# A change to a kernel

A Trainium2 kernel in raw Bass. Each change is traced through the code before it is run; then its result is given, and at the end why.

## The inputs

From the reference program:

~~~python
D_MODEL = 1024
BATCH = 1
SEQ = 1024
DEPTH = 1
DEC_BATCH = 8
DEC_SEQ = 16
PAST_LEN = 512
CHUNK = 64
RET_HEADS = 4
RET_DK = D_MODEL // RET_HEADS
RET_DV = D_MODEL // RET_HEADS
HG_DK = 128
HG_HEADS = D_MODEL // HG_DK
HG_DV = D_MODEL // HG_HEADS
HG_BLOCK = 16
D_FF = 4 * D_MODEL
ROPE_BASE = 10000.0
EPS = 1e-6
RET_QK = RET_HEADS * RET_DK
RET_V = RET_HEADS * RET_DV
HG_QK = HG_HEADS * HG_DK
HG_V = HG_HEADS * HG_DV
IN_SIZES = (RET_QK, RET_QK, RET_V, RET_V, HG_QK, HG_QK, HG_V, HG_V, D_MODEL, D_MODEL)
D_IN = RET_QK * 2 + RET_V * 2 + HG_QK * 2 + HG_V * 2 + D_MODEL * 2
kernel_name = 'retnet_hgrn2_gated_parallel_stream'
_drawn_inputs = setup_inputs
def setup_inputs(seed: int = 0) -> dict:
    key = jax.random.key(seed)
    ks = jax.random.split(key, 16)
    f32 = jnp.float32
    nrm = lambda k, shape, s: jax.random.normal(k, shape, f32) * s
    return {
        'x_prompt': nrm(ks[0], (BATCH, SEQ, D_MODEL), 1.0),
        'x_sample': nrm(ks[1], (DEC_BATCH, DEC_SEQ, D_MODEL), 1.0),
        'state_ret': nrm(ks[2], (DEPTH, DEC_BATCH, RET_HEADS, RET_DK, RET_DV), 0.5),
        'state_hgrn': nrm(ks[3], (DEPTH, DEC_BATCH, HG_HEADS, HG_DK, HG_DV), 0.5),
        'lb_logits': nrm(ks[4], (DEPTH + 1, HG_QK), 0.5),
        'w_in': nrm(ks[5], (DEPTH, D_MODEL, D_IN), D_MODEL ** -0.5),
        'w_a': nrm(ks[6], (DEPTH, RET_V, D_MODEL), RET_V ** -0.5),
        'w_b': nrm(ks[7], (DEPTH, HG_V, D_MODEL), HG_V ** -0.5),
        'w_out': nrm(ks[8], (DEPTH, D_MODEL, D_MODEL), D_MODEL ** -0.5),
        'w_up': nrm(ks[9], (DEPTH, D_MODEL, D_FF), D_MODEL ** -0.5),
        'w_down': nrm(ks[10], (DEPTH, D_FF, D_MODEL), D_FF ** -0.5),
        'g_pre_mix': 1.0 + nrm(ks[11], (DEPTH, D_MODEL), 0.05),
        'g_post_mix': 1.0 + nrm(ks[12], (DEPTH, D_MODEL), 0.05),
        'g_pre_ffn': 1.0 + nrm(ks[13], (DEPTH, D_MODEL), 0.05),
        'g_post_ffn': 1.0 + nrm(ks[14], (DEPTH, D_MODEL), 0.05),
    }
def setup_inputs(seed=0):
    import zlib
    import numpy as np
    out = dict(_drawn_inputs(seed))
    spreads = {}
    factors = {}
    for name, (base, spread) in spreads.items():
        noise = np.random.default_rng([zlib.crc32(name.encode()), seed]).standard_normal(out[name].shape)
        drawn = base * np.exp(spread * noise) if base else spread * noise
        out[name] = __import__('jax').numpy.asarray(drawn.astype(out[name].dtype))
    for name, factor in factors.items():
        out[name] = (out[name] * factor).astype(out[name].dtype)
    return out
~~~

## The kernel

This version passes the check below. Parts that the changes do not touch are left out, as marked.

~~~python
import concourse.bass as bass
from concourse import mybir
from contextlib import ExitStack
F32 = mybir.dt.float32
F32R = mybir.dt.float32r
U32 = mybir.dt.uint32
ALU = mybir.AluOpType
ACT = mybir.ActivationFunctionType
P = 128
D = 1024
KT = D // P
TP = 1024
NS, TS = 8, 16
T = TP + NS * TS
NT = T // P
NTP = TP // P
CH = T // 3
NC = 3
TPC = NT // NC
RH, RD = 4, 256
HH, HD = 8, 128
# ... lines 22 to 44 left out
def program(nc, a, o, scr):
    ctx = ExitStack()
    with ctx:
        def sem(name):
            return ctx.enter_context(nc.semaphore(name))
        def sb(name, shape, dt=F32, stack=ctx):
            return stack.enter_context(nc.sbuf_tensor(name, shape, dt))
# ... lines 52 to 57 left out
        WRAW = [sb(f"WRAW{i}", [P, 1024]) for i in range(2)]
        WHI = [sb(f"WHI{i}", [P, KT, P], F32R) for i in range(2)]
        WLO = [sb(f"WLO{i}", [P, KT, P], F32R) for i in range(2)]
        ident = sb("ident", [P, P])
        gcol = sb("gcol", [P, 2, KT])
        mhalf = sb("mhalf", [P, 1])
        LB = sb("LB", [P, 2, HH])
        LBM = sb("LBM", [P, HH])
        LBC = sb("LBC", [P, 2, HH])
        ssc = sb("ssc", [P, 2 * NT])
        msc = sb("msc", [P, 2 * NT])
        rsc = sb("rsc", [P, 2 * NT])
        dss, dms, drs = sb("dss", [P, 2 * NT]), sb("dms", [P, NT]), sb("drs", [P, NT])
# ... lines 71 to 76 stand in the diff
        TM = [sb(f"TM{i}", [P, 4, P], F32, p0) for i in range(2)]
        SQJ = sb("SQJ", [P, D], F32, p0)
        p0.close()
        pa = ExitStack()
        ZST = [sb(f"ZST{i}", [P, T], F32, pa) for i in range(2)]
        KVT = [sb(f"KVT{i}", [P, 2, 256], F32, pa) for i in range(2)]
        ATT = [sb(f"ATT{i}", [P, P], F32, pa) for i in range(2)]
        SQ = sb("SQ", [P, 2, CH], F32, pa)
        SG = sb("SG", [P, 2, CH], F32, pa)
        MS = sb("MS", [P, TPC], F32, pa)
        RST = sb("RST", [P, TPC], F32, pa)
        DG = sb("DG", [P, TPC, P], F32, pa)
        UB = sb("UB", [P, 2, CH], F32, pa)
# ... lines 90 to 96 stand in the diff
        KR = sb("KR", [P, 2, T], F32, pr)
        CS = sb("CS", [P, 2, T], F32, pr)
        RTMP = sb("RTMP", [P, 2, CH], F32, pr)
        PTMP = sb("PTMP", [P, 2, CH], F32, pr)
        ZQ = sb("ZQ", [P, 2, T], F32, pr)
        ZK = sb("ZK", [P, 2, T], F32, pr)
        ZG = [sb(f"ZG{i}", [P, 2, CH], F32, pr) for i in range(2)]
        QX = ZQ
        HC = sb("HC", [P, 4 * P + 12], F32, pr)
        XI = HC[:, 0:2 * P].rearrange("p (a n) -> p a n", a=2)
        DM = HC[:, 2 * P:4 * P].rearrange("p (a n) -> p a n", a=2)
        ZETA, G128, G16 = (HC[:, 4 * P + i:4 * P + i + 1] for i in range(3))
        SR = sb("SR", [P, 2, RD], F32, pr)
        S8B = sb("S8B", [P, 4, 2, RD], F32, pr)
        S8A = ZK[:, :, :].rearrange("p a t -> p (a t)")[:, 0:4 * 2 * RD].rearrange("p (b d e) -> p b d e", b=4, d=2)
        KZ8 = [sb(f"KZ8{i}", [P, RD], F32, pr) for i in range(2)]
        pr.close()
        ph = ExitStack()
        HZ = [sb(f"HZ{i}", [P, T], F32, ph) for i in range(4)]
        FG = HZ[1]
        KE = [sb(f"KE{i}", [P, LEV - 1, CH], F32, ph) for i in range(2)]
        UAX = [sb(f"UAX{i}", [P, CH], F32, ph) for i in range(2)]
        FT = sb("FT", [P, CH], F32, ph)
        KK, PP, RR = (sb(n, [P, T], F32, ph) for n in ("KK", "PP", "RR"))
        QP, KRH = (sb(n, [P, T], F32, ph) for n in ("QP", "KRH"))
        OH = QP
# ... lines 123 to 129 stand in the diff
        ph.close()
        pa.close()
        pb = ExitStack()
        MIX = sb("MIX", [P, KT, T], F32, pb)
        pb1 = ExitStack()
        UR1 = sb("UR1", [P, KT, T], F32, pb1)
        pb1.close()
        sb("hold_wo", [P, 2 * KT * D], F32, pb)
        MG = [sb(f"MG{i}", [P, T], F32, pb) for i in range(2)]
        pb.close()
        pd = ExitStack()
        sb("hold_mix", [P, KT, T], F32, pd)
        WOH, WOL = sb("WOH", [P, KT, D], F32R, pd), sb("WOL", [P, KT, D], F32R, pd)
# ... lines 143 to 170 left out
        class Heads:
            def __init__(self, k):
# ... lines 173 to 177 left out
                self.t_full, self.kv = sem(f"{k}_t_full"), sem(f"{k}_kv")
                self.sc, self.att = sem(f"{k}_sc"), sem(f"{k}_att")
                self.o_full, self.o_ev = sem(f"{k}_o_full"), sem(f"{k}_o_ev")
                self.st_full, self.st_ev = sem(f"{k}_st_full"), sem(f"{k}_st_ev")
                self.kz8 = sem(f"{k}_kz8")
                self.sq, self.rb, self.ms = sem(f"{k}_sq"), sem(f"{k}_rb"), sem(f"{k}_ms")
                self.sg, self.w_ok, self.u_ok = sem(f"{k}_sg"), sem(f"{k}_w_ok"), sem(f"{k}_u_ok")
# ... lines 185 to 187 left out
        R, H = Heads("r"), Heads("h")
# ... lines 189 to 210 left out
        def z_block(n):
            if n < 32:
                h, j = divmod(n, 8)
                return (j // 2) * D + h * RD + (j % 2) * P, n
            if n < 40:
                h, j = divmod(n - 32, 4)
                return (4 + j) * D + h * HD, n
            i, j = divmod(n - 40, HG_BLOCKS)
            if i < 6 and j < 4:
                return (4 + j) * D + (i + 2) * HD, 40 + 4 * i + j
# ... lines 221 to 248 left out
        def ret_mixed(e):
            e.wait_ge(R.att, 9 * RH + 1)
        def ret_done(e):
            e.wait_ge(R.u_st, 16 * 3 * RH + 16)
            e.wait_ge(R.sr_st, 16 * RH + 16)
            for s in R.s8_st:
                e.wait_ge(s, 32 * RH + 16)
        def hg_done(e):
            e.wait_ge(H.u_st, 16 * 3 * HH + 16)
            e.wait_ge(H.sr_st, 16 * HH + 16)
            e.wait_ge(H.s8_st[0], 16 * HH + 16)
# ... lines 260 to 263 left out
        def _(sp):
# ... lines 265 to 277 left out
            def rows(tt, dst, s):
# ... lines 279 to 281 left out
            def store_u(h, c):
                sp.wait_ge(H.u_ok, 3 * h + c + 2)
                sp.dma_start(us[KT + h, :, c * CH:(c + 1) * CH], UB[:, 0, :]).then_inc(H.u_st, 16)
            for tt in range(2):
                rows(tt, XR[tt], x_in[tt])
# ... lines 287 to 289 left out
            for tt in range(2, NT):
                rows(tt, XR[tt], x_in[tt])
# ... lines 292 to 298 left out
            sp.dma_start(RM[:, :], a["c_rows"]).then_inc(c_in2, 16)
# ... lines 300 to 305 left out
            for h in range(RH):
                for j in range(8):
# ... lines 308 to 310 left out
                    if j == 0:
                        z_stored(n - 1)
                        if h:
                            sp.wait_ge(R.o_ev, 9 * h + 1)
                            sp.wait_ge(R.u_ok, 3 * h + 1)
                            sp.wait_ge(R.st_ev, 16 * h + 1)
# ... lines 317 to 336 left out
                    for c in range(NC):
                        if j == (4, 5, 7)[c]:
# ... lines 339 to 342 left out
                            sp.dma_start(us[2 * h:2 * h + 2, :, c * CH:(c + 1) * CH].rearrange("e p t -> p e t"),
                                         UB[:, :, :]).then_inc(R.u_st, 16)
                sp.wait_ge(R.st_ev, 16 * h + 9)
                sp.dma_start(o["ret_p"][0, 0, h].rearrange("(d p) e -> p d e", p=P), SR[:, :, :]).then_inc(R.sr_st, 16)
                sp.wait_ge(R.st_ev, 16 * h + 17)
                for g, t8 in enumerate((S8A, S8B[:, :, :, :])):
# ... lines 349 to 354 left out
            def load_ua():
# ... lines 356 to 360 left out
                for c in (1, 2):
                    cs = slice(c * CH, (c + 1) * CH)
# ... lines 363 to 368 left out
            for h in range(HH):
                for j in range(HG_BLOCKS):
# ... lines 371 to 381 left out
                    if j == HG_BLOCKS - 1:
                        sp.wait_ge(H.att, 9 * h + 10)
                        if h < HH - 1:
# ... lines 385 to 391 left out
                sp.wait_ge(H.st_ev, 16 * h + 9)
                sp.dma_start(o["hg_p"][0, 0, h], SH[:, :]).then_inc(H.sr_st, 16)
                sp.wait_ge(H.st_ev, 16 * h + 17)
# ... lines 395 to 414 left out
            for t in range(NT):
                if t >= 2:
                    sp.wait_ge(d_x1, t - 1)
                rows(t, XI2[t % 2], xi_in[t % 2])
# ... lines 419 to 455 left out
            sp.wait_ge(H.sr_st, 16 * HH + 16)
            sp.wait_ge(H.s8_st[0], 16 * HH + 16)
        @block.tensor
        def _(pe):
# ... lines 460 to 469 left out
            def gemm(n, m, p, c, first=False, w=None, part=range(KT), beside=None):
# ... lines 471 to 474 left out
                s = slice(c * CH, (c + 1) * CH)
# ... lines 476 to 483 left out
            for s in (R.rb, H.rb, R.st_full, H.st_full):
# ... lines 485 to 494 left out
            pe.wait_ge(n_xh, 2 * NT)
            pe.wait_ge(n_xl, 2 * NT)
            gemm(0, 0, 0, NC - 1, first=True)
            for c in range(NC):
                gemm(1, 0, 1, c)
            with pe.Fori(1, 4) as m:
                for p in range(2):
                    for c in range(NC):
                        gemm(2 * m + p, m, p, c)
            def ret_a(h, t):
                s = slice(t * P, (t + 1) * P)
                if t == 0:
# ... lines 507 to 513 stand in the diff
                for e in range(2):
                    last = pe.transpose(PT[:, (2 + e) * P:(3 + e) * P], KR[:, e, s], ident[:, :])
                last.then_inc(R.t_full, 1)
                pe.wait_ge(R.att, 9 * h + t + 1)
                pe.matmul(PSC[:, 0:P], KR[:, 0, s], QR[:, 0, s], start=True, stop=False)
                pe.matmul(PSC[:, 0:P], KR[:, 1, s], QR[:, 1, s], start=False, stop=True).then_inc(R.sc, 1)
            def ret_b(h, t):
                s = slice(t * P, (t + 1) * P)
                kv, at = KVT[t % 2], ATT[t % 2]
                pe.wait_ge(R.kv, 9 * h + t + 2)
                pe.wait_ge(R.att, 9 * h + t + 2)
                pe.wait_ge(R.o_ev, 9 * h + t + 1)
                pe.wait_ge(R.st_ev, 16 * h + t + 1)
                for e in range(2):
                    es = slice(e * P, (e + 1) * P)
                    last = pe.matmul(PO[:, es], kv[:, 0, es], at[:, :], start=(e == 0), stop=(t == 0), skip_group_check=True)
                    if 0 < t < NT - 1:
                        for d in range(2):
                            last = pe.matmul(PO[:, es], SR[:, d, es], QX[:, d, s], start=False, stop=(d == 1), skip_group_check=True)
                last.then_inc(R.o_full, 1)
                for d in range(2):
                    last = pe.matmul(PST[:, d * RD:(d + 1) * RD], kv[:, 1, d * P:(d + 1) * P], kv[:, 0, :],
                                     start=(d == 0), stop=(d == 1), skip_group_check=True)
                last.then_inc(R.st_full, 1)
            def stream_out(h, b, e):
                st = S8A[:, b, :, :] if b < 4 else S8B[:, b - 4, :, :]
                if b == 0 and e == 0:
                    pe.wait_ge(R.o_ev, 9 * h + NT)
                    pe.wait_ge(R.s8_in[0], 32 * h + 32)
                    pe.wait_ge(R.s8_in[1], 32 * h + 32)
                for d in range(2):
                    pe.matmul(PO[:, e * P + b * TS:e * P + (b + 1) * TS], st[:, d, e * P:(e + 1) * P],
                              QX[:, d, TP + b * TS:TP + (b + 1) * TS], start=(b + d + e == 0), stop=False,
                              skip_group_check=True)
            def ret_b8(h):
# ... lines 549 to 566 stand in the diff
                    last = pe.matmul(PO[:, es], kv[:, 0, es], at[:, :], start=False, stop=True, skip_group_check=True)
                last.then_inc(R.o_full, 1)
            def head_sum(K, h, c, ne):
                pe.wait_ge(K.sq, 3 * h + c + 1)
                pe.wait_ge(K.w_ok, 3 * h + c + 1)
                if c == 2:
                    pe.wait_ge(K.st_ev, 16 * h + 17)
                for r in range(TPC):
                    for e in range(ne):
                        last = pe.matmul(PRB[:, r:r + 1], SQ[:, e, r * P:(r + 1) * P], ones[:, 0:1],
                                         start=(e == 0), stop=(e == ne - 1))
                last.then_inc(K.rb, 1)
            def head_spread(K, h, c):
                pe.wait_ge(K.dg, 3 * h + c + 1)
                pe.matmul(PRB[:, 0:CH], ones[:, :], DG[:, :, :].rearrange("p r t -> p (r t)"),
                          start=True, stop=True).then_inc(K.rbb, 1)
            with pe.Fori(0, RH) as h:
                for s in range(RET_SLOTS):
                    j, c = divmod(s, NC)
                    gemm(8 + 8 * h + j, 4 + 4 * h + j // 2, j % 2, c,
                         beside=(lambda b: stream_out(h, b, 0)) if s == RA + NT else None)
                    for i in range(NC):
                        if s == R_NORM[i]:
                            head_sum(R, h, i, 2)
                        if s == R_NORM[i] + 1:
                            head_spread(R, h, i)
                    for t in range(NT):
                        if s == RA + t:
                            ret_a(h, t)
                        if s == RA + 1 + t:
                            ret_b(h, t) if t < NT - 1 else ret_b8(h)
            def hg_a(h, t):
                s = slice(t * P, (t + 1) * P)
                c, r = divmod(t, TPC)
# ... lines 601 to 607 stand in the diff
                pe.wait_ge(H.kv, 9 * h + t + 1)
                pe.wait_ge(H.att, 9 * h + t + 1)
                pe.transpose(PT[:, 0:P], HZ[2][:, s], ident[:, :])
                pe.transpose(PT[:, P:2 * P], KRH[:, s], ident[:, :]).then_inc(H.t_full, 1)
                pe.matmul(PSC[:, 0:64], KK[:, s], HZ[0][:, t * P:(t + 1) * P:2], start=True, stop=True,
                          skip_group_check=True)
                kt = slice(r * P, (r + 1) * P)
                qt = slice(r * 64, (r + 1) * 64)
                last = pe.matmul(PSC[:, 64:192].rearrange("p (l n) -> p l n", l=2), KE[c % 2][:, 0, kt],
                                 QE[c % 2][:, 0:2, qt], start=True, stop=True, skip_group_check=True)
                for l in range(2, LEV if t < NT - 1 else LEVS):
                    last = pe.matmul(PSC[:, 64 + 64 * l:128 + 64 * l], KE[c % 2][:, l - 1, kt], QE[c % 2][:, l, qt],
                                     start=True, stop=True, skip_group_check=True)
                last.then_inc(H.sc, 1)
            def hg_b(h, t):
                s = slice(t * P, (t + 1) * P)
                kv, at = KVT[t % 2], ATT[t % 2]
                pe.wait_ge(H.kv, 9 * h + t + 2)
                pe.wait_ge(H.att, 9 * h + t + 2)
                pe.wait_ge(H.o_ev, 9 * h + t + 1)
                pe.wait_ge(H.st_ev, 16 * h + t + 1)
                if t == NT - 1:
                    pe.wait_ge(H.s8_in[0], 16 * h + 16)
                last = pe.matmul(PO[:, 0:P], kv[:, 0, 0:P], at[:, :], start=True, stop=(t == 0), skip_group_check=True)
                if 0 < t < NT - 1:
                    last = pe.matmul(PO[:, 0:P], SH[:, :], QP[:, s], start=False, stop=True, skip_group_check=True)
                if t == NT - 1:
                    for b in range(NS):
                        last = pe.matmul(PO[:, b * TS:(b + 1) * TS], SH8[:, b, :], QP[:, TP + b * TS:TP + (b + 1) * TS],
                                         start=False, stop=(b == NS - 1), skip_group_check=True)
                last.then_inc(H.o_full, 1)
# ... lines 639 to 654 stand in the diff
            pe.wait_ge(R.w_ok, 3 * RH + 1)
            def hg_pair(i):
                for u in range(2):
                    h = 2 * i + u
                    for s in range(HG_SLOTS):
                        j, c = divmod(s, NC)
                        jj = HG_BLOCKS * u + j
                        gemm(40 + 10 * i + jj, 20 + 5 * i + jj // 2, jj % 2, c)
                        for x in range(NC):
                            if s == H_NORM[x]:
                                head_sum(H, h, x, 1)
                            if s == H_NORM[x] + 1:
                                head_spread(H, h, x)
# ... lines 668 to 671 left out
            with pe.Fori(0, HH // 2) as i:
# ... lines 673 to 684 left out
                            for c in range(NC):
                                gemm(NRB + 2 * i + p, None, p, c)
                else:
                    for n in range(NRB + KT + 2, NB1):
                        for c in range(NC):
                            gemm(n, None, n % 2, c, w=w_item(n))
            def up(g, b, c):
                s = slice(c * CH, (c + 1) * CH)
                for k in range(KT):
                    pe.matmul(psum[c][:, 0:CH], WHI[b % 2][:, k, :], XH[:, k, s], start=(k == 0), stop=False)
                    pe.matmul(psum[c][:, 0:CH], WHI[b % 2][:, k, :], XL[:, k, s], start=False, stop=False)
                    last = pe.matmul(psum[c][:, 0:CH], WLO[b % 2][:, k, :], XH[:, k, s], start=False, stop=(k == KT - 1))
# ... lines 697 to 703 stand in the diff
            pe.wait_ge(H.w_ok, 3 * HH + 1)
            for t in range(NT + 2):
                if t < NT:
                    s = slice(t * P, (t + 1) * P)
                    pe.wait_ge(sp_hi, 6 * KT + KT * (t // TPC + 1))
                    pe.wait_ge(sp_lo, 6 * KT + KT * (t // TPC + 1))
                    if t == 1:
                        pe.wait_ge(ev, NC * NB1 - 1)
                    if t == 2:
                        pe.wait_ge(ev, NC * NB1)
                    if t >= 2:
                        pe.wait_ge(d_x1, t - 1)
                    for q in range(2):
                        bank = row_bank(t, q)
                        ns = slice(512 * q, 512 * (q + 1))
                        for k in range(KT):
                            pe.matmul(bank[:, :], XH[:, k, s], WOH[:, k, ns], start=(k == 0), stop=False)
                            pe.matmul(bank[:, :], XH[:, k, s], WOL[:, k, ns], start=False, stop=False)
                            last = pe.matmul(bank[:, :], XL[:, k, s], WOH[:, k, ns], start=False, stop=(k == KT - 1))
# ... lines 723 to 735 left out
            def mlp(g, first):
# ... lines 737 to 744 left out
                for t in range(NT):
                    s = slice(t * P, (t + 1) * P)
                    pe.wait_ge(f_ul, 12 * g + 10 + t // TPC)
                    for q in range(2):
                        x = 2 * t + q
                        bank = psum[3 + x % 5]
                        ns = slice(512 * q, 512 * (q + 1))
# ... lines 752 to 755 left out
                        for k in range(4):
                            pe.matmul(bank[:, :], UH[:, k, s], WDH[:, k, ns], start=(k == 0), stop=False)
                            pe.matmul(bank[:, :], UH[:, k, s], WDL[:, k, ns], start=False, stop=False)
                            last = pe.matmul(bank[:, :], UL[:, k, s], WDH[:, k, ns], start=False, stop=(k == 3))
# ... lines 760 to 764 left out
        def _(act):
            ch = Chain(act, act_ch)
            def copy(dst, src):
                return act.activation(dst, src, ACT.Copy)
# ... lines 769 to 792 left out
            for tt in range(NT + 1):
                if tt < NT - 1:
                    first_sq(tt + 1)
                if tt < NT:
# ... lines 797 to 799 left out
                    act.activation(HR[tt % 2][:, :], XR[tt][:, :], ACT.Copy, scale=rsc[:, tt:tt + 1]).then_inc(n_hr, 1)
# ... lines 801 to 808 left out
            for s in (R.kv, R.o_ev, R.kz8, H.kv, H.o_ev, H.kz8):
# ... lines 810 to 820 left out
                    evac(n, 0, n, c, first=True)
            with act.Fori(1, 4) as m:
                for p in range(2):
                    for c in range(NC):
                        block_slot(2 * m + p, m, p, c)
            def kv_ret(h, t):
                act.wait_ge(R.t_full, 9 * h + t + 1)
                act.wait_ge(R.st_full, 16 * h + (t if t >= 2 else 1))
                if t == 0:
                    act.wait_ge(R.in_[3], 16 * h + 16)
                if t < NT - 1:
                    copy(KVT[t % 2][:, 0, :], PT[:, 0:RD])
# ... lines 833 to 843 stand in the diff
                act.wait_ge(K.rb, 3 * h + c + 1)
                act.activation(SQ[:, 0:ne, :], src, ACT.Square).then_inc(K.sq, 1)
                act.wait_ge(g_in, g_v)
                act.wait_ge(K.u_ok, 3 * h + c + 1)
                act.activation(SG[:, 0:ne, :], gate, ACT.Sigmoid).then_inc(K.sg, 1)
            with act.Fori(0, RH) as h:
                for s in range(RET_SLOTS):
                    j, c = divmod(s, NC)
                    block_slot(8 + 8 * h + j, 4 + 4 * h + j // 2, j % 2, c)
                    for t in range(NT):
# ... lines 854 to 866 stand in the diff
                            if i == 1:
                                g_v = 16 * h + 16
                            head_sq(R, h, i, 2, QX[:, :, i * CH:(i + 1) * CH], ZG[i % 2][:, :, :], R.g_in[i % 2], g_v)
            ret_mixed(act)
            def kv_hg(h, t):
                act.wait_ge(H.t_full, 9 * h + t + 1)
                act.wait_ge(H.st_full, 10 * h + (t if t >= 2 else 1))
                if t < NT - 1:
                    copy(KVT[t % 2][:, :, 0:P], PT[:, 0:2 * P].rearrange("p (a d) -> p a d", a=2)).then_inc(H.kv, 1)
# ... lines 876 to 882 stand in the diff
                act.wait_ge(H.in_[1], 16 * h + 16)
                act.activation(FG[:, :], HZ[1][:, :], ACT.Sigmoid).then_inc(H.f_ok, 1)
            def piece(i):
                c, k = divmod(i % (3 * KT), KT)
                cs = slice(c * CH, (c + 1) * CH)
                if i < 3 * KT:
                    act.wait_ge(ua_in[c], 48 if c else 64)
                    copy(XH[:, k, cs], UA[c][k]).then_inc(sp_hi, 1)
                else:
                    act.wait_ge(ur1_in[k], 16)
                    copy(XH[:, k, cs], UR1[:, k, cs]).then_inc(sp_hi, 1)
            def hg_pair(i, last):
# ... lines 895 to 922 left out
            with act.Fori(0, HH // 2 - 1) as i:
                hg_pair(i, False)
            hg_pair(HH // 2 - 1, True)
# ... lines 926 to 1011 left out
        def _(dve):
# ... lines 1013 to 1018 left out
            def norm_ms(tt):
                dve.wait_ge(n_ss, tt + 1)
                dve.tensor_scalar(msc[:, tt:tt + 1], ssc[:, tt:tt + 1], 1.0 / D, EPS, ALU.mult, ALU.add).then_inc(n_ms, 1)
# ... lines 1022 to 1026 left out
            def norm_cols(tt, tm, which, t):
# ... lines 1028 to 1036 left out
                for g in range(2):
                    dve.wait_ge(n_xh, 2 * tt + g + 1)
                    ks, ts = slice(4 * g, 4 * g + 4), slice(t * P, (t + 1) * P)
# ... lines 1040 to 1043 left out
            dve.tensor_tensor(LB[:, :, :], LB[:, :, :], LBM[:, :].unsqueeze(1).to_broadcast([P, 2, HH]),
# ... lines 1045 to 1056 left out
            ch(dve.tensor_tensor(LBM[:, :], LB[:, 0, :], LB[:, 1, :], ALU.add))
            ch(dve.reciprocal(LBM[:, :], LBM[:, :]))
            ch(dve.tensor_tensor(LBC[:, 0, :], LB[:, 0, :], LBM[:, :], ALU.mult))
            ch(dve.tensor_scalar(LBC[:, 1, :], LBC[:, 0, :], -1.0, 1.0, ALU.mult, ALU.add))
            ch(dve.memset(ones[:, :], 1.0))
            ch.reset()
            for s in (R.att, R.st_ev, R.ms, R.u_ok, R.w_ok, H.att, H.st_ev, H.ms, H.u_ok, H.w_ok):
# ... lines 1064 to 1068 left out
            def norm_sum(K, h, c, width):
                dve.wait_ge(K.rb, 3 * h + c + 2)
                dve.tensor_scalar(MS[:, :], PRB[:, 0:TPC], 1.0 / width, EPS, ALU.mult, ALU.add).then_inc(K.ms, 1)
# ... lines 1072 to 1074 left out
            def gated(K, h, c, ne, src):
                dve.wait_ge(K.gt, 3 * h + c + 1)
                dve.wait_ge(K.rbb, 3 * h + c + 1)
                dve.tensor_tensor(SG[:, 0:ne, :], SG[:, 0:ne, :],
                                  PRB[:, 0:CH].unsqueeze(1).to_broadcast([P, ne, CH]), ALU.mult).then_inc(K.w_ok, 1)
                dve.wait_ge(K.w_ok, 3 * h + c + 2)
                dve.wait_ge(K.u_st, 48 * h + 16 * c + 16)
                dve.tensor_tensor(UB[:, 0:ne, :], SG[:, 0:ne, :], src, ALU.mult).then_inc(K.u_ok, 1)
            def rotate_q(h, c):
                s = slice(c * CH, (c + 1) * CH)
# ... lines 1085 to 1090 left out
                ch(dve.tensor_tensor(QR[:, 1, s], RTMP[:, 0, :], RTMP[:, 1, :], ALU.add))
# ... lines 1092 to 1098 left out
            def rotate_k0(c):
                s = slice(c * CH, (c + 1) * CH)
# ... lines 1101 to 1104 left out
            with dve.Fori(0, RH) as h:
                for s in range(RET_SLOTS):
# ... lines 1107 to 1110 left out
                    for i in range(NC):
                        if s == R_NORM[i]:
                            norm_sum(R, h, i, RD)
# ... lines 1114 to 1125 left out
                    for t in range(NT):
                        if s == RA + t:
                            dve.wait_ge(R.sc, 9 * h + t + 1)
                            dve.wait_ge(R.st_full, 16 * h + (t if t >= 2 else 1))
                            dve.tensor_tensor(ATT[t % 2][:, :], PSC[:, 0:P], DM[:, t // NTP, :], ALU.mult).then_inc(R.att, 1)
                        if s == RA + 1 + t and t < NT - 1:
                            dve.wait_ge(R.st_full, 16 * h + t + 2)
                            pst = PST[:, :].rearrange("p (d e) -> p d e", d=2)
                            if t == 0:
                                dve.wait_ge(R.sr_st, 16 * h + 16)
                                dve.tensor_copy(SR[:, :, :], pst).then_inc(R.st_ev, 1)
                            else:
                                dve.wait_ge(R.st_ev, 16 * h + t + 1)
                                dve.scalar_tensor_tensor(SR[:, :, :], SR[:, :, :], G128, pst, ALU.mult, ALU.add)\
                                   .then_inc(R.st_ev, 1)
# ... lines 1141 to 1150 stand in the diff
                s = slice(c * CH, (c + 1) * CH)
                if part == 0:
                    ch(dve.tensor_copy(PP[:, s], FG[:, s]))
                for l in (range(0, 3), range(3, LEV))[part]:
                    w = 1 << l
                    n = CH if l < LEVS or c < NC - 1 else CH - P
                    v = lambda x: x[:, c * CH:c * CH + n].rearrange("p (g a w) -> p g a w", a=2, w=w)
                    q = QE[c % 2][:, l, 0:n // 2].rearrange("p (g w) -> p g w", w=w)
                    pp = v(PP)
                    if l:
                        dve.tensor_tensor(q, v(HZ[0])[:, :, 1, :], pp[:, :, 1, :], ALU.mult)
                    else:
# ... lines 1163 to 1168 left out
            def weights(h, t):
                dve.wait_ge(H.sc, 9 * h + t + 1)
                dve.wait_ge(H.st_full, 10 * h + (t if t >= 2 else 1))
                at = ATT[t % 2]
                ch(dve.tensor_tensor(at[:, :].rearrange("p (g a) -> p a g", a=2),
                                     PSC[:, 0:P].rearrange("p (a g) -> p a g", a=2), MB[:, :, :], ALU.mult))
                for l in range(1, LEV if t < NT - 1 else LEVS):
                    w = 1 << l
                    src = PSC[:, 64 + 64 * l:128 + 64 * l]
# ... lines 1178 to 1182 left out
                last.then_inc(H.att, 1)
            def forget(h):
                dve.wait_ge(H.f_ok, h + 1)
                ch(dve.tensor_scalar(FG[:, :], FG[:, :], LBC[:, 1, bass.ds(h, 1)], LBC[:, 0, bass.ds(h, 1)],
                                     ALU.mult, ALU.add))
                ch(dve.tensor_scalar(KK[:, :], FG[:, :], -1.0, 1.0, ALU.mult, ALU.add))
                dve.sem_inc(H.fk, 1)
                dve.wait_ge(H.in_[0], 16 * h + 16)
            def piece(i):
                dve.wait_ge(sp_hi, i + 1)
                c, k = divmod(i % (3 * KT), KT)
                cs = slice(c * CH, (c + 1) * CH)
                src = UA[c][k] if i < 3 * KT else UR1[:, k, cs]
                dve.tensor_tensor(XL[:, k, cs], src, plain(XH[:, k, cs]), ALU.subtract).then_inc(sp_lo, 1)
            def hg_pair(i, final):
                for u in range(2):
                    h = 2 * i + u
                    end = final and u == 1
                    for s in range(HG_SLOTS):
# ... lines 1202 to 1206 left out
                        for x in range(NC):
                            if s == H_NORM[x]:
                                norm_sum(H, h, x, HD)
# ... lines 1210 to 1216 left out
                            weights(h, s - HA)
                        if s > HA and s - HA - 1 < NT:
                            t = s - HA - 1
                            if t < NT - 1:
                                dve.wait_ge(H.st_full, 10 * h + t + 2)
                                if t == 0:
                                    dve.wait_ge(H.sr_st, 16 * h + 16)
                                    dve.tensor_copy(SH[:, :], PST[:, 0:P]).then_inc(H.st_ev, 1)
                                else:
                                    dve.wait_ge(H.st_ev, 16 * h + t + 1)
                                    e = (t + 1) * P - 1
                                    dve.scalar_tensor_tensor(SH[:, :], SH[:, :], PP[:, e:e + 1], PST[:, 0:P],
# ... lines 1229 to 1240 stand in the diff
                            prep_q(h + 1, 0, s - HG_SLOTS + 2)
                        if end and s >= HG_SLOTS - 2:
                            for x in range(KT):
                                piece(KT * (s - HG_SLOTS + 2) + x)
                    ch.reset()
                if final:
                    for x in range(KT):
                        piece(2 * KT + x)
                else:
                    wlo_block(51 + 10 * i, 1)
            ret_done(dve)
            wlo_block(41, 1)
# ... lines 1253 to 1256 left out
            with dve.Fori(0, HH // 2 - 1) as i:
                hg_pair(i, False)
            hg_pair(HH // 2 - 1, True)
# ... lines 1260 to 1264 left out
            for k in range(2 * KT):
# ... lines 1266 to 1272 left out
                for c in range(NC):
                    s = slice(c * CH, (c + 1) * CH)
# ... lines 1275 to 1277 left out
                    else:
                        ch(dve.tensor_tensor(MG[k % 2][:, s], psum[c][:, 0:CH], MG[k % 2][:, s], ALU.mult))
                        dve.tensor_tensor(MIX[:, k - KT, s], MIX[:, k - KT, s], MG[k % 2][:, s], ALU.add).then_inc(ev, 1)
# ... lines 1281 to 1288 left out
            for t in range(NT + 2):
                if t < NT:
                    dve.wait_ge(d_ss, t + 1)
                    ch(dve.tensor_tensor(dss[:, 2 * t:2 * t + 1], dss[:, 2 * t:2 * t + 1], dss[:, 2 * t + 1:2 * t + 2], ALU.add))
                    dve.tensor_scalar(dms[:, t:t + 1], dss[:, 2 * t:2 * t + 1], 1.0 / D, EPS, ALU.mult, ALU.add).then_inc(d_ms, 1)
# ... lines 1294 to 1297 left out
                    for q in range(2):
                        ns = slice(512 * q, 512 * (q + 1))
                        ch(dve.scalar_tensor_tensor(X1R[t % 2][:, ns], row_bank(t, q)[:, :], drs[:, t:t + 1],
                                                    GB[:, ns], ALU.mult, ALU.mult))
                    dve.tensor_tensor(X1R[t % 2][:, :], X1R[t % 2][:, :], XI2[t % 2][:, :], ALU.add).then_inc(d_x1, 1)
# ... lines 1303 to 1313 left out
            def finish(t):
                dve.wait_ge(y_ss, t + 1)
                dve.tensor_scalar(yms[:, t:t + 1], yss[:, t:t + 1], 1.0 / D, EPS, ALU.mult, ALU.add).then_inc(y_ms, 1)
# ... lines 1317 to 1322 left out
                dve.tensor_tensor(OF[t % 2][:, :], OF[t % 2][:, :], X1F[t % 2][:, :], ALU.add).then_inc(y_ok, 1)
            def mlp(g, last):
# ... lines 1325 to 1332 left out
                for b in range(4):
                    for c in range(NC):
# ... lines 1335 to 1344 left out
                        us_ = slice(c * CH, (c + 1) * CH)
# ... lines 1346 to 1349 left out
                for x in range(2 * NT):
                    t, q = divmod(x, 2)
                    ns = slice(512 * q, 512 * (q + 1))
                    dve.wait_ge(dn, 18 * g + x + 2)
                    dve.tensor_tensor(ACC[:, t, ns], ACC[:, t, ns], psum[3 + x % 5][:, :], ALU.add).then_inc(dn_ev, 1)
# ... lines 1355 to 1361 left out
        def _(pool):
# ... lines 1363 to 1371 left out
            def gate(K, h, c, ne, g):
                pool.wait_ge(K.sg, 3 * h + c + 1)
                pool.tensor_tensor(SG[:, 0:ne, :], SG[:, 0:ne, :], g, ALU.mult).then_inc(K.gt, 1)
# ... lines 1375 to 1379 left out
            with pool.Fori(0, RH) as h:
                pool.wait_ge(R.in_[1], 16 * h + 16)
                pool.wait_ge(R.att, 9 * h + 1)
                for c in range(NC):
                    s = slice(c * CH, (c + 1) * CH)
# ... lines 1385 to 1387 left out
                    last = pool.tensor_tensor(KR[:, 1, s], PTMP[:, 0, :], PTMP[:, 1, :], ALU.add)
# ... lines 1389 to 1399 left out
            def prep_k(h, c):
                s = slice(c * CH, (c + 1) * CH)
# ... lines 1402 to 1425 left out
            def hg_head(h, last):
                prep_k(h, 1)
                pool.wait_ge(H.att, 9 * h + 4)
# ... lines 1429 to 1431 left out
                if not last:
                    pool.wait_ge(H.fk, h + 2)
                    pool.wait_ge(H.att, 9 * h + 10)
# ... lines 1435 to 1439 left out
            with pool.Fori(0, HH - 1) as h:
                hg_head(h, False)
            hg_head(HH - 1, True)
# ... lines 1443 to 1460 left out
_OUTS = [("y_p", (1, TP, D)), ("y_s", (NS, TS, D)), ("ret_p", (1, 1, RH, RD, RD)), ("hg_p", (1, 1, HH, HD, HD)),
         ("ret_s", (1, NS, RH, RD, RD)), ("hg_s", (1, NS, HH, HD, HD))]
def shape_tables(np):
    f = np.float32
    inv = (f(10000.0) ** (-np.arange(0, RD, 2, dtype=f) / f(RD))).astype(f)
    pos = np.concatenate([np.arange(TP), PAST + np.arange(NS * TS) % TS]).astype(f)
    ang = (inv[:, None] * pos[None, :]).astype(f)
    rope = np.stack([np.cos(ang), np.sin(ang)], axis=1).astype(f)
    gam = np.log(1.0 - np.exp(np.linspace(np.log(1.0 / 32), np.log(1.0 / 512), RH))).astype(f).astype(np.float64)
    i = np.arange(P)
    ret = np.zeros((RH, P, 4 * P + 12), f)
    for h in range(RH):
        lg = gam[h]
        ret[h, :, 0:P] = np.exp((i + 1) * lg)[None]
        ret[h, :, P:2 * P] = np.exp((i % TS + 1) * lg)[None]
        m, n = i[:, None], i[None, :]
        ret[h, :, 2 * P:3 * P] = np.where(m // 64 <= n // 64, np.exp(np.abs(n - m) * lg), 0) * RD ** -0.5
        ret[h, :, 3 * P:4 * P] = np.where(m // TS == n // TS, np.exp(np.abs(n - m) * lg), 0) * RD ** -0.5
# ... lines 1479 to 1486 stand in the diff
        t = np.arange(64) // w * 2 * w + w + np.arange(64) % w
        mask[:, l] = (i[:, None] // w == t[None, :] // w - 1)
    base = np.zeros((P, 2, 64), f)
# ... lines 1490 to 1496 stand in the diff
    import concourse.bacc as _bacc
    from concourse import mybir as _mybir
    from concourse.bass_utils import run_bass_kernel_spmd as _run
    nc = _bacc.Bacc("TRN2", target_bir_lowering=False, num_devices=1)
    data = {n: _np.ascontiguousarray(inputs[n]) for n in _INS}
    data["g_pre_cols"] = _np.ascontiguousarray(
        _np.stack([inputs["g_pre_mix"], inputs["g_pre_ffn"]]).reshape(2, KT, P).transpose(2, 0, 1))
    data["lb_cols"] = _np.ascontiguousarray(_np.asarray(inputs["lb_logits"]).reshape(2, HH, P).transpose(2, 0, 1))
    data.update(shape_tables(_np))
    arrays, a, o = {}, {}, {}
    for name, x in data.items():
        arrays[f"in_{name}"] = x
# ... lines 1509 to 1516 left out
~~~

## The check

Each version is built for the chip and then run in the instruction-level simulator with its race detector on. The run must end, and the outputs must be finite and agree with the reference within bounds. A version can fail by a data race, a semaphore race, a deadlock, NaN or inf, wrong values, a read of memory that it has not written, or a refusal by the build. The simulator fills memory that was never written with NaN and refuses most reads of bytes that still belong to an earlier tile.

## Change 1, to the kernel above

~~~diff
--- before.py
+++ after.py
@@ -71,6 +71,8 @@
         yss, yms, yrs = (sb(n, [P, NT]) for n in ("yss", "yms", "yrs"))
         psum = [ctx.enter_context(nc.psum_tensor(f"bank{i}", [P, 512], F32)) for i in range(8)]
         PT, PSC, PRB, PO, PST = psum[3], psum[4], psum[5], psum[6], psum[7]
+        STREAMS = [(2 * j + b, b, j) for b in range(2) for j in range(4)]
+        PS4 = (PT, PSC, PRB, PST)
         p0 = ExitStack()
         XR = [sb(f"XR{i}", [P, D], F32, p0) for i in range(NT)]
         HR = [sb(f"HR{i}", [P, D], F32, p0) for i in range(2)]
@@ -90,7 +92,7 @@
         ones = sb("ones", [P, P], F32, pa)
         MK = sb("MK", [P, LEV, 64], U32, pa)
         MB = sb("MB", [P, 2, 64], F32, pa)
-        RM = sb("RM", [P, NS], F32, pa)
+        RM = sb("RM", [P, 2], F32, pa)
         pr = ExitStack()
         ZV = sb("ZV", [P, 2, T], F32, pr)
         QR = sb("QR", [P, 2, T], F32, pr)
@@ -123,7 +125,7 @@
         QE = [sb(f"QE{i}", [P, LEV, CH // 2], F32, ph) for i in range(2)]
         SH = sb("SH", [P, HD], F32, ph)
         SH8 = sb("SH8", [P, NS, HD], F32, ph)
-        KM8 = [(SQ, SG, UB)[b // 3][:, 1, (b % 3) * HD:(b % 3 + 1) * HD] for b in range(NS)]
+        KM8 = [SQ[:, 1, b * HD:(b + 1) * HD] for b in range(2)]
         URAW = sb("URAW", [P, CH], F32, ph)
         UA = [[HZ[k // NC][:, k % NC * CH:(k % NC + 1) * CH] for k in range(KT - 1)] + [URAW[:, :]]] + \
             [[KE[i][:, k, :] for k in range(LEV - 1)] + [UAX[i][:, :], HZ[2][:, (i + 1) * CH:(i + 2) * CH]] for i in range(2)]
@@ -507,7 +509,8 @@
                     pe.wait_ge(R.in_[2], 16 * h + 16)
                     pe.wait_ge(R.q_ok, h + 1)
                     pe.wait_ge(R.k_ok, h + 1)
-                    pe.wait_ge(R.kz8, 8 * h + 1)
+                    pe.wait_ge(R.kz8, 2 * h + 1)
+                    pe.wait_ge(R.st_ev, 16 * h + 1)
                 pe.wait_ge(R.kv, 9 * h + t + 1)
                 for e in range(2):
                     pe.transpose(PT[:, e * P:(e + 1) * P], ZV[:, e, s], ident[:, :])
@@ -549,18 +552,23 @@
                 kv, at = KVT[0], ATT[0]
                 pe.wait_ge(R.kv, 9 * h + NT + 1)
                 pe.wait_ge(R.st_ev, 16 * h + NT)
+                pe.wait_ge(R.kz8, 2 * h + 3)
+                pe.wait_ge(R.att, 9 * h + NT + 1)
+                pe.wait_ge(R.w_ok, 3 * h + 3)
+                def stream_state(r):
+                    for d in range(2):
+                        for j in range(4):
+                            if r and d == 0:
+                                pe.wait_ge(R.st_ev, 16 * h + 10 + j)
+                            g = slice(32 * j, 32 * j + 32)
+                            last = pe.matmul(PS4[j][:, d * RD:(d + 1) * RD], KZ8[r][g, d * P:(d + 1) * P], kv[g, 0, :],
+                                             start=(d == 0), stop=(d == 1), skip_group_check=True)
+                            if d == 1:
+                                last.then_inc(R.st_full, 1)
+                stream_state(0)
                 for b in range(NS):
                     stream_out(h, b, 1)
-                    bank = (PST, PRB)[b % 2]
-                    pe.wait_ge(R.kz8, 8 * h + b + 2)
-                    if b == 1:
-                        pe.wait_ge(R.w_ok, 3 * h + 3)
-                    if b >= 2:
-                        pe.wait_ge(R.st_ev, 16 * h + 8 + b)
-                    for d in range(2):
-                        last = pe.matmul(bank[:, d * RD:(d + 1) * RD], KZ8[b % 2][:, d * P:(d + 1) * P], kv[:, 0, :],
-                                         start=(d == 0), stop=(d == 1), skip_group_check=True)
-                    last.then_inc(R.st_full, 1)
+                stream_state(1)
                 pe.wait_ge(R.att, 9 * h + NT + 1)
                 for e in range(2):
                     es = slice(e * P, (e + 1) * P)
@@ -601,7 +609,8 @@
                 if t == 0:
                     pe.wait_ge(H.in_[2], 16 * h + 16)
                     pe.wait_ge(H.fk, h + 1)
-                    pe.wait_ge(H.kz8, 8 * h + 1)
+                    pe.wait_ge(H.kz8, 2 * h + 1)
+                    pe.wait_ge(H.st_ev, 16 * h + 1)
                 if r == 0:
                     pe.wait_ge(H.q_ok, 3 * h + c + 1)
                     pe.wait_ge(H.k_ok, 3 * h + c + 1)
@@ -639,16 +648,15 @@
                 if t < NT - 1:
                     pe.matmul(PST[:, 0:P], kv[:, 1, 0:P], kv[:, 0, 0:P], start=True, stop=True).then_inc(H.st_full, 1)
                     return
-                pe.wait_ge(H.kz8, 8 * h + 9)
-                for b in range(NS):
-                    if b == 4:
-                        pe.wait_ge(H.w_ok, 3 * h + 3)
-                    last = pe.matmul((PST, PRB)[b // 4][:, b % 4 * P:(b % 4 + 1) * P], KM8[b], kv[:, 0, 0:P],
-                                     start=True, stop=True, skip_group_check=True)
-                    if b % 4 == 3:
-                        last.then_inc(H.st_full, 1)
+                pe.wait_ge(H.kz8, 2 * h + 3)
+                pe.wait_ge(H.w_ok, 3 * h + 3)
+                for b, r, j in STREAMS:
+                    g = slice(32 * j, 32 * j + 32)
+                    last = pe.matmul(PS4[j][:, r * P:(r + 1) * P], KM8[r][g, :], kv[g, 0, 0:P], start=True, stop=True,
+                                     skip_group_check=True)
+                last.then_inc(H.st_full, 2)
             pe.wait_ge(R.kv, 9 * RH + 1)
-            pe.wait_ge(R.kz8, 8 * RH + 1)
+            pe.wait_ge(R.kz8, 2 * RH + 1)
             pe.wait_ge(R.att, 9 * RH + 1)
             pe.wait_ge(R.o_ev, 9 * RH + 1)
             pe.wait_ge(R.st_ev, 16 * RH + 1)
@@ -697,7 +705,7 @@
                 last.then_inc(mm, 1)
             pe.wait_ge(w_lo, W_OUT + KT)
             pe.wait_ge(H.kv, 9 * HH + 1)
-            pe.wait_ge(H.kz8, 8 * HH + 1)
+            pe.wait_ge(H.kz8, 2 * HH + 1)
             pe.wait_ge(H.att, 9 * HH + 1)
             pe.wait_ge(H.o_ev, 9 * HH + 1)
             pe.wait_ge(H.st_ev, 16 * HH + 1)
@@ -833,11 +841,9 @@
                     act.activation(KVT[t % 2][:, 1, :], PT[:, RD:2 * RD], ACT.Copy, scale=ZETA).then_inc(R.kv, 1)
                 else:
                     copy(KVT[t % 2][:, 0, :], PT[:, 0:RD]).then_inc(R.kv, 1)
-            def kz_ret(h, streams):
-                for b in streams:
-                    if b >= 2:
-                        act.wait_ge(R.st_full, 16 * h + 8 + b)
-                    act.activation(KZ8[b % 2][:, :], PT[:, RD:2 * RD], ACT.Copy,
+            def kz_ret(h):
+                for b in range(2):
+                    act.activation(KZ8[b][:, :], PT[:, RD:2 * RD], ACT.Copy,
                                    scale=HC[:, 4 * P + 3 + b:4 * P + 4 + b]).then_inc(R.kz8, 1)
             def head_sq(K, h, c, ne, src, gate, g_in, g_v):
                 act.wait_ge(K.o_ev, 9 * h + TPC * c + TPC + 1)
@@ -854,13 +860,11 @@
                         if s == RA + t:
                             kv_ret(h, t)
                         if s == RA + 1 + t:
-                            if t == NT - 1:
-                                kz_ret(h, range(2, NS))
                             act.wait_ge(R.o_full, 9 * h + t + 1)
                             copy(QX[:, :, t * P:(t + 1) * P],
                                  PO[:, 0:RD].rearrange("p (e t) -> p e t", e=2)).then_inc(R.o_ev, 1)
                     if s == RA + NT - 1:
-                        kz_ret(h, range(2))
+                        kz_ret(h)
                     for i in range(NC):
                         if s == R_NORM[i] - 1:
                             g_v = 32 * h + (16, 16, 32)[i]
@@ -876,7 +880,7 @@
                 else:
                     copy(KVT[t % 2][:, 0, 0:P], PT[:, 0:P]).then_inc(H.kv, 1)
             def kz_hg(h):
-                for b in range(NS):
+                for b in range(2):
                     act.activation(KM8[b], PT[:, P:2 * P], ACT.Copy, scale=RM[:, b:b + 1]).then_inc(H.kz8, 1)
             act.wait_ge(c_in2, 64)
             def forget(h):
@@ -1141,10 +1145,10 @@
                         if s == RA + 1 + t and t == NT - 1:
                             dve.wait_ge(R.s8_in[0], 32 * h + 32)
                             dve.wait_ge(R.s8_in[1], 32 * h + 32)
-                            for b in range(NS):
+                            for y, (b, r, q) in enumerate(STREAMS):
                                 st = S8A[:, b, :, :] if b < 4 else S8B[:, b - 4, :, :]
-                                dve.wait_ge(R.st_full, 16 * h + b + 10)
-                                dve.scalar_tensor_tensor(st, st, G16, (PST, PRB)[b % 2][:, :].rearrange(
+                                dve.wait_ge(R.st_full, 16 * h + y + 10)
+                                dve.scalar_tensor_tensor(st, st, G16, PS4[q][:, :].rearrange(
                                     "p (d e) -> p d e", d=2), ALU.mult, ALU.add).then_inc(R.st_ev, 1)
                 ch.reset()
             def prep_q(h, c, part):
@@ -1229,12 +1233,12 @@
                                                              ALU.mult, ALU.add).then_inc(H.st_ev, 1)
                             else:
                                 dve.wait_ge(H.s8_in[0], 16 * h + 16)
-                                for b in range(NS):
+                                for y, (b, r, q) in enumerate(STREAMS):
                                     e = TP + (b + 1) * TS - 1
-                                    if b % 4 == 0:
-                                        dve.wait_ge(H.st_full, 10 * h + b // 4 + 10)
+                                    if y == 0:
+                                        dve.wait_ge(H.st_full, 10 * h + 11)
                                     dve.scalar_tensor_tensor(SH8[:, b, :], SH8[:, b, :], PP[:, e:e + 1],
-                                                             (PST, PRB)[b // 4][:, b % 4 * P:(b % 4 + 1) * P], ALU.mult, ALU.add).then_inc(H.st_ev, 1)
+                                                             PS4[q][:, r * P:(r + 1) * P], ALU.mult, ALU.add).then_inc(H.st_ev, 1)
                         if s >= HG_SLOTS - 2 and not end:
                             if s == HG_SLOTS - 2:
                                 forget(h + 1)
@@ -1479,8 +1483,8 @@
         ret[h, :, 4 * P] = np.exp((P - 1 - i) * lg) * RD ** -0.5
         ret[h, :, 4 * P + 1] = np.exp(P * lg)
         ret[h, :, 4 * P + 2] = np.exp(TS * lg)
-        for b in range(NS):
-            ret[h, :, 4 * P + 3 + b] = np.where(i // TS == b, np.exp((TS - 1 - i % TS) * lg), 0) * RD ** -0.5
+        for b in range(2):
+            ret[h, :, 4 * P + 3 + b] = np.where(i // TS % 2 == b, np.exp((TS - 1 - i % TS) * lg), 0) * RD ** -0.5
     mask = np.zeros((P, LEV, 64), np.uint32)
     for l in range(LEV):
         w = 1 << l
@@ -1490,7 +1494,7 @@
     base[np.arange(0, P, 2), 0, np.arange(64)] = 1
     for a in range(2):
         base[2 * np.arange(64) + a, 1, np.arange(64)] = 1
-    rows = (i[:, None] // TS == np.arange(NS)[None]).astype(f)
+    rows = (i[:, None] // TS % 2 == np.arange(2)[None]).astype(f)
     return {"c_rope": rope, "c_ret": ret, "c_mask": mask, "c_base": base, "c_rows": rows, "c_ident": np.eye(P, dtype=f)}
 def kernel(**inputs):
     import numpy as _np
~~~

### Trace

1. Hunks in order.
- Names: `STREAMS` gives y=0..3 as streams 0,2,4,6 (r=0, j=0..3) and y=4..7 as 1,3,5,7; `PS4` is banks 3, 4, 5, 7.
- `RM` shrinks to [P,2]; `KM8` shrinks to two slices of `SQ[:,1,:]`.
- `ret_a`: `R.kz8` target 2h+1, new wait `R.st_ev` 16h+1.
- `ret_b8`: `stream_state(0)`, then the eight `stream_out(h,b,1)`, then `stream_state(1)`; K=32 row groups into PT, PSC, PRB, PST.
- `hg_a`, `hg_b`: `H.kz8` targets, a new `st_ev` wait, eight K=32 matmuls, one `H.st_full` += 2.
- Final `kz8` waits: 2*RH+1 and 2*HH+1.
- ACT: `kz_ret`, `kz_hg` make two masked copies; the second `kz_ret` call is gone.
- DVE: both stream updates follow `STREAMS`.
- Tables: `c_ret` columns 3, 4 and `c_rows` become parity masks.

2. Masks. For stream b=2j+r, rows 16b..16b+15 lie in group 32j..32j+31, and `i // TS % 2 == r` keeps exactly those within the group. For b=5: j=2, r=1, rows 80..95 of 64..95. `RM` [128,2] matches `c_rows` [128,2]. `HC` keeps 4P+12 columns, and only +3 and +4 are read for the masks. The values agree.

3. Operand legality. Stationary `KZ8[r][g, ...]` and moving `kv[g, 0, :]` both start at partition 0, 32, 64 or 96 and have 32 rows; the Trainium skill's tensor engine page lists those starts. Output of `[P, 256]` fp32 is half a bank. Row tiles j use four different banks, so the rule against two row tiles writing one bank at once is met. With d=0 `start=True` clears the bank's bits and d=1 overwrites the other half; nothing is lost.

4. Retention semaphore counts. `R.st_full` begins at 1; eight prompt tiles make 16h+9. `stream_state(0)` increments at each d=1, j=0..3: 16h+10..13; `stream_state(1)` gives 14..17. DVE waits `16 * h + y + 10`: y=0 needs 10, y=4 needs 14, y=7 needs 17. `R.st_ev` stands at 16h+9 before streams; y=j raises it to 16h+10+j, the value PE awaits before rewriting bank j. There is no counting fault, and no cycle: y=0..3 depend only on round 0.

5. Are the four banks free at round 0? PT: readers are `kv_ret` and `kz_ret`, closed by `R.kv` 9h+NT+1 and `R.kz8` 2h+3. PSC: the reader is DVE's ATT product for t=8, closed by `R.att` 9h+NT+1 = 9h+10. PRB: `gated` for chunks 0 and 1, closed by `R.w_ok` 3h+3. PST: the eighth state update, closed by `R.st_ev` 16h+NT+1? The printed wait is `16 * h + NT` with NT=9, that is 16h+9, all eight updates plus the initial one. All four are free.

6. What did the removed block carry? Previously each trip ran `stream_out(h, b, 1)` and then the matmuls whose `then_inc(R.st_full, 1)` released stream b to DVE. So the reads of state b preceded the increment on PE, where matmuls complete in program order. That ordering protected the old state, since DVE writes `st` in place: `dve.scalar_tensor_tensor(st, st, G16, PS4[q]...)`.

7. Is it still protected? In the new order `stream_state(0)` comes first. After its j=0, d=1 matmul, `R.st_full` reaches 16h+10. DVE at y=0 passes `dve.wait_ge(R.st_full, 16 * h + y + 10)` and writes `S8A[:, 0, :, :]`, all of d and e. PE has yet to issue `stream_out(h, 0, 1)`, which reads `st[:, d, e * P:(e + 1) * P]` of the same tile as a matmul operand. Likewise y=1, 2, 3 write streams 2, 4, 6 on values 11, 12, 13, all before the loop `for b in range(NS): stream_out(h, b, 1)`.

8. Could another wait order them? DVE's other printed waits in that branch are `R.s8_in[0]` and `[1]` at 32h+32, which concern loads. `stream_out` increments nothing. The first PE increment after the e=1 loop is in `stream_state(1)` (j=0, d=1), and it sits behind PE's wait for `st_ev` 16h+10, which y=0 itself produces. So no wait ahead of y=0 could require the e=1 reads to be done without a deadlock; hidden lines cannot supply the order. On PE, `stream_out` waits only at b=0, e=0. Streams 1, 3, 5, 7 are covered, since their increments follow the loop. Streams 0, 2, 4, 6 have an unordered read and write in SBUF from head 0 on; a read that lost would use the decayed, updated state in output half e=1.

9. HGRN side. `SH8` reads by `hg_b` into PO come before the stream matmuls, whose last does `then_inc(H.st_full, 2)`: 10h+9 becomes 10h+11, DVE's target. So that in-place update follows all reads. PT is guarded by `H.kv` and `H.kz8` 2h+3, PSC by `H.att`, PRB by `H.w_ok` 3h+3. Later `hg_a` reuse is guarded by `st_ev` 16h+1. An increment of 2 is unusual: the skill's overview says compute semaphores increment by 1. Whether the builder objects to 2 is not shown, so this stays a smaller risk.

10. `KZ8` reuse across heads: `kz_ret(h+1)` follows `kv_ret` for t=8, whose `t_full` comes from PE after all of head h's `ret_b8`. `KM8` lies in `SQ[:,1]`, which `head_sq` with ne=1 does not touch. These are safe.

11. Weighing. The order of `stream_state(0)` ahead of `stream_out(h, b, 1)` leaves DVE's write of states 0, 2, 4, 6 unordered against PE's reads on every schedule, in the first retention head. The expected result is a data race report on the S8 state in SBUF, ahead of any wrong output. The +2 increment is the only competing risk.

Verdict before the run: it fails with a data race (chance of passing: 4 in 100).

### Result

The version failed with a data race.

~~~text
RaceCondition: Single-core race (core 0)
WRITE(ZK) without proper synchronization with prior op READ(ZK) which is PE instruction #1233, but this WRITE is only synchronized with PE instructions through #1229.
Prior Instruction I-2213 :  PE Matmult out=[dt.float32@bank6_set+128:[[512, 128], [1, 16]]] in=[dt.float32@ZQ_set+1024:[[2304, 128], [1, 16]], dt.float32@ZK_set+128:[[2304, 128], [1, 128]]] start_tensor_calc=False stop_tensor_calc=False tile_size=(128, 128) tile_position=(0, 0) 
Current Instruction I-8882 : DVE TensorScalarPtr wait:S[r_st_full]>=R[DVE_tmp_8879] out=[dt.float32@ZK_set:[[2304, 128], [1, 512]]] in=[dt.float32@ZK_set:[[2304, 128], [1, 512]], dt.float32@HC_set+514:[[524, 128], [1, 1]], dt.float32@bank3_set:[[512, 128], [1, 512]]] op0=AluOpType.mult reverse0=False op1=AluOpType.add reverse1=False apply_transpose=False is_tensor_scalar_addr=False is_scalar_tensor_tensor=True is_tensor_tensor_scan=False negate_second_output=False  update:S[r_st_ev]++1
~~~

## Trying a fix

Step 7 found it. DVE I-8882 writes `ZK`, which holds `S8A`, after `r_st_full`, covering PE only through #1229; the read #1233 belongs to stream 0's later `stream_out`. Streams 0, 2, 4, 6 must be read before `stream_state(0)`; odd ones may stay between rounds.

~~~diff
--- before.py
+++ after.py
@@ -566,6 +566,8 @@
                             if d == 1:
                                 last.then_inc(R.st_full, 1)
+                for b in range(0, NS, 2):
+                    stream_out(h, b, 1)
                 stream_state(0)
-                for b in range(NS):
+                for b in range(1, NS, 2):
                     stream_out(h, b, 1)
                 stream_state(1)
~~~

Each `R.st_full` increment now follows the reads of the stream whose state it releases, since PE completes matmuls in program order. Counts stay 16h+10 to 16h+17. With e=1 every `stream_out` has `start=False` on its own columns, so the new order leaves `PO` unchanged. What remains is a fault the first race hid, perhaps in the HGRN part, whose counts and bank guards look sound. Chance of passing: 88 in 100.

The patched version passed the check.

The pass confirms the cause and that the named race is gone; the patched version was not run on a chip. The patch cures the fault. DVE's updates that round 0 releases can no longer run beside the even streams' e=1 reads; the odd reads stay between the rounds. "must be read before `stream_state(0)`" is too strong: each even stream's reads need only precede its own `last.then_inc(R.st_full, 1)`.

## Why change 1 failed

The deciding rule is from the code: the reads of a state have to precede, on PE, the increment that lets DVE overwrite that state in place. Before the change, `stream_out(h, b, 1)` stood ahead of stream b's increment. The Trainium skill's architecture overview agrees: engines synchronize only through semaphores, and unsynchronized access to one memory is a real hazard. A chip could therefore compute half e=1 from updated state; not run.

The trace in hindsight. Steps 6 to 8 decided it, and they hold: the removed block's order, the early increment, and the proof that no other wait can stand in. The recounted values hold too: 16h+10 to 16h+13 in round 0, 16h+14 to 16h+17 in round 1, and 10h+9 plus 2 giving DVE's 10h+11.

Step 9's doubt about `last.then_inc(H.st_full, 2)` is settled for build and simulator, since the patched version keeps that line and passes; the chip was not run. The same pass shows the row-group matmuls of step 3 and the bank guards of step 5 accepted by the check.

To carry over. When code that pairs reads of a buffer with the semaphore increment releasing its overwrite is reordered or split into batches, check for each element that every read still precedes, on the engine that reads, an increment for which the overwrite waits.
